# A change to a kernel

A Trainium2 kernel in Tile. Each change is traced through the code before it is run; then its result is given, and at the end why.

## The reference

~~~python
import math
import jax, jax.numpy as jnp
from jax import lax
import numpy as np
D_MODEL = 1024
BATCH = 1
SEQ = 512
DEPTH = 1
D_MIX = D_MODEL
D_SSM = D_MIX // 2
D_FNO = D_MIX - D_SSM
SSM_GROUP = 16
N_SSM_GROUPS = D_SSM // SSM_GROUP
SSM_STATE = 64
N_FOURIER_GROUPS = 4
FOURIER_GROUP = D_FNO // N_FOURIER_GROUPS
DT_MIN = 1e-3
DT_MAX = 1e-1
PEER_HEADS = 8
PEER_NKEYS = 128
PEER_EXPERTS = PEER_NKEYS * PEER_NKEYS
PEER_TOPK = 16
PEER_QDIM = 256
PEER_HALF = PEER_QDIM // 2
PEER_BLOCK = 128
RMS_EPS = 1e-6
kernel_name = "hybrid_s5_fnet_peer_encoder_block"
def rmsnorm(x, g):
    xf = x.astype(jnp.float32)
    y = xf * lax.rsqrt(jnp.mean(xf * xf, axis=-1, keepdims=True) + RMS_EPS)
    return (y * g.astype(jnp.float32)).astype(x.dtype)
def _ssm_combine(e_i, e_j):
    a_i, b_i = e_i
    a_j, b_j = e_j
    return a_j * a_i, a_j * b_i + b_j
def s5_scan(u, a_re, a_im, log_step, b_re, b_im, c_re, c_im, reverse):
    f32 = jnp.float32
    lam = lax.complex(a_re.astype(f32), a_im.astype(f32))
    step = jnp.exp(log_step.astype(f32))[:, None]
    lam_bar = jnp.exp(lam * step)
    b = lax.complex(b_re.astype(f32), b_im.astype(f32))
    b_bar = ((lam_bar - 1.0) / lam)[..., None] * b
    c = lax.complex(c_re.astype(f32), c_im.astype(f32))
    bu = jnp.einsum("gpc,bsgc->bsgp", b_bar, u.astype(jnp.complex64))
    a = jnp.broadcast_to(lam_bar, (1, u.shape[1]) + lam_bar.shape)
    _, states = lax.associative_scan(_ssm_combine, (a, bu), axis=1, reverse=reverse)
    return jnp.einsum("gcp,bsgp->bsgc", c, states).real
def token_mixer(h, w_in, ssm_a_re, ssm_a_im, ssm_log_step, ssm_b_re, ssm_b_im,
                ssm_c_re, ssm_c_im, ssm_d, w_glu, w_fourier, w_out):
    bsz, seq, _ = h.shape
    f32 = jnp.float32
    z = h @ w_in
    u = z[..., :D_SSM].astype(f32).reshape(bsz, seq, N_SSM_GROUPS, SSM_GROUP)
    y = (s5_scan(u, ssm_a_re[0], ssm_a_im[0], ssm_log_step[0], ssm_b_re[0], ssm_b_im[0],
                 ssm_c_re[0], ssm_c_im[0], reverse=False)
         + s5_scan(u, ssm_a_re[1], ssm_a_im[1], ssm_log_step[1], ssm_b_re[1], ssm_b_im[1],
                   ssm_c_re[1], ssm_c_im[1], reverse=True)
         + ssm_d.astype(f32) * u)
    y = jax.nn.gelu(y.reshape(bsz, seq, D_SSM), approximate=False)
    y_ssm = (y * jax.nn.sigmoid(y @ w_glu.astype(f32))).astype(h.dtype)
    f = z[..., D_SSM:].astype(f32).reshape(bsz, seq, N_FOURIER_GROUPS, FOURIER_GROUP)
    f = jnp.fft.fft2(f, axes=(1, 3), norm="ortho").real.astype(h.dtype)
    y_fno = jnp.einsum("bsgc,gcd->bsgd", f, w_fourier).reshape(bsz, seq, D_FNO)
    return jnp.concatenate([y_ssm, y_fno], axis=-1) @ w_out
def peer_ffn(h, w_query, sub_keys, expert_u, expert_v):
    bsz, seq, d = h.shape
    tokens = h.reshape(-1, PEER_BLOCK, d)
    def block(xb):
        t = xb.shape[0]
        q = (xb @ w_query).reshape(t, PEER_HEADS, 2, PEER_HALF)
        scores = jnp.einsum("thpd,hpkd->thpk", q, sub_keys).astype(jnp.float32)
        s_val, s_idx = lax.top_k(scores, PEER_TOPK)
        cand = s_val[:, :, 0, :, None] + s_val[:, :, 1, None, :]
        cand_idx = s_idx[:, :, 0, :, None] * PEER_NKEYS + s_idx[:, :, 1, None, :]
        n_cand = PEER_TOPK * PEER_TOPK
        top_val, top_pos = lax.top_k(cand.reshape(t, PEER_HEADS, n_cand), PEER_TOPK)
        expert_idx = jnp.take_along_axis(cand_idx.reshape(t, PEER_HEADS, n_cand), top_pos, axis=-1)
        gate = jax.nn.softmax(top_val, axis=-1)
        u_sel = expert_u[expert_idx]
        v_sel = expert_v[expert_idx]
        pre = jnp.einsum("thkd,td->thk", u_sel, xb).astype(jnp.float32)
        act = (jax.nn.gelu(pre, approximate=False) * gate).astype(xb.dtype)
        return jnp.einsum("thk,thkd->td", act, v_sel)
    return lax.map(block, tokens).reshape(bsz, seq, d)
def setup_inputs(seed: int = 0) -> dict:
    key = jax.random.key(seed)
    ks = jax.random.split(key, 20)
    nrm = jax.random.normal
    G, P, Cg = N_SSM_GROUPS, SSM_STATE, SSM_GROUP
    n_idx = jnp.arange(P, dtype=jnp.float32)
    x = nrm(ks[0], (BATCH, SEQ, D_MODEL), jnp.float32)
    norm1_g = 1.0 + 0.02 * nrm(ks[1], (DEPTH, D_MODEL), jnp.float32)
    w_in = nrm(ks[2], (DEPTH, D_MODEL, D_MIX), jnp.float32) * D_MODEL ** -0.5
    ssm_a_re = -0.5 + 0.01 * nrm(ks[3], (DEPTH, 2, G, P), jnp.float32)
    ssm_a_im = math.pi * n_idx + 0.01 * nrm(ks[4], (DEPTH, 2, G, P), jnp.float32)
    ssm_log_step = jax.random.uniform(ks[5], (DEPTH, 2, G), jnp.float32,
                                      math.log(DT_MIN), math.log(DT_MAX))
    b_scale = (2.0 * Cg) ** -0.5
    ssm_b_re = nrm(ks[6], (DEPTH, 2, G, P, Cg), jnp.float32) * b_scale
    ssm_b_im = nrm(ks[7], (DEPTH, 2, G, P, Cg), jnp.float32) * b_scale
    c_scale = P ** -0.5
    ssm_c_re = nrm(ks[8], (DEPTH, 2, G, Cg, P), jnp.float32) * c_scale
    ssm_c_im = nrm(ks[9], (DEPTH, 2, G, Cg, P), jnp.float32) * c_scale
    ssm_d = nrm(ks[10], (DEPTH, G, Cg), jnp.float32)
    w_glu = nrm(ks[11], (DEPTH, D_SSM, D_SSM), jnp.float32) * D_SSM ** -0.5
    w_fourier = nrm(ks[12], (DEPTH, N_FOURIER_GROUPS, FOURIER_GROUP, FOURIER_GROUP),
                    jnp.float32) * FOURIER_GROUP ** -0.5
    w_out = nrm(ks[13], (DEPTH, D_MIX, D_MODEL), jnp.float32) * D_MIX ** -0.5
    norm2_g = 1.0 + 0.02 * nrm(ks[14], (DEPTH, D_MODEL), jnp.float32)
    w_query = nrm(ks[15], (DEPTH, D_MODEL, PEER_HEADS * PEER_QDIM), jnp.float32) * D_MODEL ** -0.5
    sub_keys = nrm(ks[16], (DEPTH, PEER_HEADS, 2, PEER_NKEYS, PEER_HALF), jnp.float32) * PEER_HALF ** -0.5
    expert_u = nrm(ks[17], (DEPTH, PEER_EXPERTS, D_MODEL), jnp.float32) * D_MODEL ** -0.5
    expert_v = nrm(ks[18], (DEPTH, PEER_EXPERTS, D_MODEL), jnp.float32) * PEER_HEADS ** -0.5
    final_g = 1.0 + 0.02 * nrm(ks[19], (D_MODEL,), jnp.float32)
    return {"x": x, "norm1_g": norm1_g, "w_in": w_in, "ssm_a_re": ssm_a_re,
            "ssm_a_im": ssm_a_im, "ssm_log_step": ssm_log_step, "ssm_b_re": ssm_b_re,
            "ssm_b_im": ssm_b_im, "ssm_c_re": ssm_c_re, "ssm_c_im": ssm_c_im,
            "ssm_d": ssm_d, "w_glu": w_glu, "w_fourier": w_fourier, "w_out": w_out,
            "norm2_g": norm2_g, "w_query": w_query, "sub_keys": sub_keys,
            "expert_u": expert_u, "expert_v": expert_v, "final_g": final_g}
def reference(x, norm1_g, w_in, ssm_a_re, ssm_a_im, ssm_log_step, ssm_b_re, ssm_b_im,
              ssm_c_re, ssm_c_im, ssm_d, w_glu, w_fourier, w_out, norm2_g, w_query,
              sub_keys, expert_u, expert_v, final_g):
    for layer in range(DEPTH):
        h = rmsnorm(x, norm1_g[layer])
        x = x + token_mixer(h, w_in[layer], ssm_a_re[layer], ssm_a_im[layer],
                            ssm_log_step[layer], ssm_b_re[layer], ssm_b_im[layer],
                            ssm_c_re[layer], ssm_c_im[layer], ssm_d[layer], w_glu[layer],
                            w_fourier[layer], w_out[layer])
        h = rmsnorm(x, norm2_g[layer])
        x = x + peer_ffn(h, w_query[layer], sub_keys[layer], expert_u[layer], expert_v[layer])
    return rmsnorm(x, final_g)
_drawn_inputs = setup_inputs
def setup_inputs(seed=0):
    import zlib
    import numpy as np
    out = dict(_drawn_inputs(seed))
    spreads = {}
    factors = {'norm1_g': 2.806,
     'ssm_a_re': 64.0,
     'final_g': 8.041,
     'ssm_b_re': 2.685,
     'ssm_b_im': 2.727,
     'ssm_c_re': 2.715,
     'ssm_c_im': 2.677,
     'norm2_g': 4.136}
    for name, (base, spread) in spreads.items():
        noise = np.random.default_rng([zlib.crc32(name.encode()), seed]).standard_normal(out[name].shape)
        drawn = base * np.exp(spread * noise) if base else spread * noise
        out[name] = __import__('jax').numpy.asarray(drawn.astype(out[name].dtype))
    for name, factor in factors.items():
        out[name] = (out[name] * factor).astype(out[name].dtype)
    return out
~~~

## The kernel

This version passes the check below. Parts that the changes do not touch are left out, as marked.

~~~python
import math
from contextlib import ExitStack
import numpy as np
import concourse.bass as bass
import concourse.tile as tile
from concourse import mybir
from concourse.masks import make_identity
FT = mybir.dt.float32
FR = mybir.dt.float32r
I32 = mybir.dt.int32
U32 = mybir.dt.uint32
AF = mybir.ActivationFunctionType
OP = mybir.AluOpType
AX = mybir.AxisListType
S, D = 512, 1024
NT = S // 128
KD = D // 128
NGRP, PST, CG = 32, 64, 16
TC = 8
NCH = S // TC
HEADS, TOPK = 8, 16
# ... lines 22 to 24 left out
NDENSE = 3
# ... lines 26 to 29 left out
NROW, AHEAD = 8, 5
# ... lines 31 to 38 left out
def bc(ap, shape):
    return ap.to_broadcast(shape)
def build(ctx, tc, A, dbg=None, stop=None):
    nc = tc.nc
    ve, se, ge, te = nc.vector, nc.scalar, nc.gpsimd, nc.tensor
    consts = ctx.enter_context(tc.tile_pool(name="consts", bufs=1))
    keep = ctx.enter_context(tc.tile_pool(name="keep", bufs=1))
    blk = ctx.enter_context(tc.tile_pool(name="blk", bufs=2))
    psum = ctx.enter_context(tc.tile_pool(name="psum", bufs=2, space=bass.MemoryType.PSUM))
    dram = ctx.enter_context(tc.tile_pool(name="dram", bufs=1, space=bass.MemoryType.DRAM))
    def bank(tag, bufs):
        return psum.tile([128, 512], FT, tag=tag, bufs=bufs, name=tag)
    def acc_bank():
        return bank("acc", 4)
    def mm_bank():
        return bank("mm", 2)
# ... lines 55 to 57 left out
        te.matmul(ps, lhsT=ah, rhs=bh, start=first, stop=False)
        te.matmul(ps, lhsT=ah, rhs=bl, start=False, stop=False)
        te.matmul(ps, lhsT=al, rhs=bh, start=False, stop=last)
    pace = [None]
    def split(raw, shape, hi, lo, eng=None):
# ... lines 63 to 68 left out
    ident = consts.tile([128, 128], FT, name="ident")
    make_identity(nc, ident)
    eps = consts.tile([128, 1], FT, name="eps")
# ... lines 72 to 75 left out
    ov = A["out"].rearrange("(k j) d -> j k d", j=TC)
    def load_x(pool):
        x = [pool.tile([128, D], FT, name=f"x{i}") for i in range(NT)]
        for i in range(NT):
# ... lines 80 to 82 left out
    def rstd_of(ss):
        r = keep.tile([128, 1], FT, tag="rstd", bufs=4, name="rstd")
        se.activation(r, ss, AF.Sqrt, bias=eps, scale=1.0 / D)
        ve.reciprocal(r, r)
        return r
    def sumsq(xt):
        ss = keep.tile([128, 1], FT, tag="ss", bufs=4, name="ss")
        scr = blk.tile([128, D], mybir.dt.bfloat16, tag="scr", bufs=1, name="scr")
        se.activation(scr, xt, AF.Square, accum_out=ss)
        return ss
    def row(pool, name, tag=None, bufs=1):
        t = pool.tile([128, D], FT, name=name, tag=tag or name, bufs=bufs)
        nc.sync.dma_start(t, bass.AP(tensor=A[name].tensor, offset=A[name].offset, ap=[[0, 128], [1, D]]))
        return t
    def normed(xt, out, g):
        r = rstd_of(sumsq(xt))
        ve.scalar_tensor_tensor(out, xt, r, g, op0=OP.mult, op1=OP.mult)
    def turned_parts(t, hi, lo, i, bank=misc_bank):
        cs = slice(i * 128, (i + 1) * 128)
        pss = []
        for k in range(0, KD, 4):
            ps = bank()
            for a in range(4):
                te.transpose(ps[:, a * 128:(a + 1) * 128], t[:, (k + a) * 128:(k + a + 1) * 128], ident)
            pss.append(ps[:, :].rearrange("p (k t) -> p k t", k=4))
        for k, src in zip(range(0, KD, 4), pss):
            se.activation(hi[:, k:k + 4, cs], src, AF.Copy)
            ve.tensor_tensor(lo[:, k:k + 4, cs], src, hi[:, k:k + 4, cs].bitcast(FT), OP.subtract)
    left = ExitStack()
    ygp = left.enter_context(tc.tile_pool(name="ygp", bufs=1))
    fpl = left.enter_context(tc.tile_pool(name="fT", bufs=1))
    s5 = ExitStack()
    sc = s5.enter_context(tc.tile_pool(name="s5c", bufs=1, side="right"))
# ... lines 116 to 128 stand in the diff
    kd = dram.tile([8, CG, 4, (2 * TC - 1) * CG], FT, name="kd")
    def load(pool, name, shape, src=None, queue=None):
        t = pool.tile(shape, FT, name=name)
# ... lines 132 to 138 stand in the diff
    def w_parts(raw, eng=None):
        h, l = (blk.tile([128, 1024], FR, tag=t, bufs=2, name=t) for t in ("whi", "wlo"))
        split(raw, None, h, l, eng)
        return [t.rearrange("p (k c) -> p k c", k=KD) for t in (h, l)]
    def zT(ps, w, ts=slice(0, S)):
        h, l = w
        for k in range(KD):
            mm3(ps[:, ts], h[:, k], l[:, k], hTh[:, k, ts], hTl[:, k, ts], k == 0, k == KD - 1)
    def z_ssm(q, ps):
        se.activation(zc[q], ps, AF.Copy)
        nc.scalar.dma_start(zd[q].rearrange("j r k -> r j k"), zc[q].rearrange("r (j k) -> r j k", j=TC)[:, ::-1])
    def cmul(pool, ore, oim, ar, ai, br, bi, shape, conj_b=False, neg_im=False, eng=None):
        e = eng or ve
        t1, t2 = (pool.tile(shape, FT, tag=f"{'gm' if eng else 'cm'}{c}", name=f"cm{c}") for c in (1, 2))
        e.tensor_tensor(t1, ar, br, OP.mult)
        e.tensor_tensor(ore, ai, bi, OP.mult)
        e.tensor_tensor(ore, t1, ore, OP.add if conj_b else OP.subtract)
        e.tensor_tensor(t2, ai, br, OP.mult)
        e.tensor_tensor(oim, ar, bi, OP.mult)
        if neg_im:
            flat = (lambda t: t.rearrange("p g n c -> p (g n c)")) if len(shape) == 4 else (lambda t: t)
            ve.scalar_tensor_tensor(flat(oim), flat(t2), -1.0, flat(oim), op0=OP.mult, op1=OP.subtract)
        else:
# ... lines 162 to 172 stand in the diff
            nc.sync.dma_start(xt[h * 64:(h + 1) * 64], xv[2 * i + h])
        return xt
    xt = [load_tile(0)]
    g1 = row(sw, "norm1_g", tag="winT", bufs=2)
    xt.append(load_tile(1))
    raws = [w_raw(0)]
    xt.append(load_tile(2))
    raws.append(w_raw(1))
    xt.append(load_tile(3))
    G = NGRP
    step = sp.tile([128, G], FT, name="step")
    se.activation(step, lst, AF.Exp)
    dre = sp.tile([128, G], FT, name="dre")
    ve.tensor_tensor(dre, are, step, OP.mult)
    NA = 7
    ang = sp.tile([128, NA, G], FT, name="ang")
    ve.tensor_tensor(ang[:, 0], aim, step, OP.mult)
    for m in range(6):
        ve.tensor_scalar(ang[:, 1 + m], ang[:, 0], float(TC * 2 ** m), None, op0=OP.mult)
    rnd = sp.tile([128, NA, G], FT, name="rnd")
    ve.tensor_scalar(rnd, ang, 1.0 / (2 * math.pi), MAGIC, op0=OP.mult, op1=OP.add)
    ve.tensor_scalar(rnd, rnd, MAGIC, None, op0=OP.subtract)
    for c in (C1, C2, C3):
        ve.scalar_tensor_tensor(ang, rnd, -c, ang, op0=OP.mult, op1=OP.add)
    ve.tensor_scalar(ang, ang, PI_LO, -PI_LO, op0=OP.min, op1=OP.max)
    r1 = sp.tile([128, G], FT, name="r1")
    se.activation(r1, dre, AF.Exp)
    r8 = sc.tile([128, G], FT, name="r8")
    se.activation(r8, dre, AF.Exp, scale=float(TC))
    csn = sp.tile([128, 2, NA, G], FT, name="csn")
    cang = sp.tile([128, NA, G], FT, name="cang")
    ve.scalar_tensor_tensor(cang, ang, -1.0, ang, op0=OP.mult, op1=OP.max)
# ... lines 205 to 218 stand in the diff
    cim = load(sp, "ssm_c_im", [128, NGRP, CG])
# ... lines 220 to 273 stand in the diff
    for m in range(6):
        for c in range(2):
            ge.tensor_copy(rot[:, c, :, 2 ** m], csn[:, c, 1 + m])
    def turns(m, gs, eng):
        n = 2 ** m
# ... lines 279 to 302 stand in the diff
        shp = [128, GQ, TC + 1, CG]
        pvq = pv[:, :, :, gs].rearrange("p c n g -> p c g n")
        cmul(sw, v[:, 0], v[:, 1], bc(ck[:, 0, gs, None, :], shp), bc(ck[:, 1, gs, None, :], shp),
             bc(pvq[:, 0, :, :, None], shp), bc(pvq[:, 1, :, :, None], shp), shp, neg_im=True)
        bb = bbs[n % 2]
        for c, t in ((0, bre), (1, bim)):
            se.activation(bb[0:64, c, :, 0:16], t[0:64, gs], AF.Copy)
            se.activation(bb[64:128, c, :, 32:48], t[64:128, gs], AF.Copy)
        win = sw.tile([128, 2, GQ, TC, CG], FT, name="win")
        shp = [128, GQ, TC, CG]
        piq = pi[:, :, :, gs].rearrange("p c n g -> p c g n")
# ... lines 314 to 322 stand in the diff
            ps = mm_bank()
            for a in range(2):
                o = ps[:48, a * 256:a * 256 + (TC + 1) * CG]
                for c in range(2):
                    te.matmul(o, lhsT=bb[:, c, a2 + a], rhs=v[:, c, a2 + a].rearrange("p n c -> p (n c)"),
                              start=c == 0, stop=c == 1)
# ... lines 329 to 357 stand in the diff
        for g in range(GQ):
# ... lines 359 to 364 stand in the diff
        ve.memset(btv[:, :, :, 0:1], 0.0)
        cmul(sw, btv[:, 0, :, 1:], btv[:, 1, :, 1:], bv[:, 0], bv[:, 1], rot[:, 0, gs], rot[:, 1, gs], shp, conj_b=True)
        st = sw.tile([128, 2, GQ * W], FT, name="st")
        for c in range(2):
            ve.tensor_tensor_scan(st[:, c], rc.rearrange("p g w -> p (g w)"), bt[:, c], 0.0, OP.mult, OP.add)
        stv = st.rearrange("p c (g w) -> p c g w", w=W)[:, :, :, :NCH]
        sx = sw.tile([128, 2, GQ, NCH], FT, name="sx", bufs=2)
        rq = [rot[:, c, gs] for c in range(2)]
        ta, tb = (sw.tile(shp, FT, tag=f"cm{c}", name=f"cm{c}") for c in (1, 2))
        for c, oper in ((0, OP.subtract), (1, OP.add)):
            ve.tensor_tensor(ta, stv[:, c], rq[0], OP.mult)
# ... lines 376 to 384 stand in the diff
            te.matmul(o, lhsT=toep[:, g], rhs=u[:, g], start=True, stop=False)
            for c in range(2):
                te.matmul(o, lhsT=v[:, c, g, 1:].rearrange("p n c -> p (n c)"), rhs=sx[:, c, g], start=False, stop=c == 1)
# ... lines 388 to 406 stand in the diff
        ash = fp.tile([128, 4, 2, 128], FR, tag="ash", name="ash")
        asl = fp.tile([128, 4, 2, 128], FR, tag="asl", name="asl")
        for c in range(2):
            ps = acc_bank()
            te.matmul(ps, lhsT=dch[:, c * 128:(c + 1) * 128], rhs=wf.rearrange("q g d -> q (g d)"), start=True, stop=True)
            psv = ps[:, :].rearrange("p (g d) -> p g d", g=4)
            se.activation(ash[:, :, c], psv, AF.Copy)
            ve.tensor_tensor(asl[:, :, c], psv, ash[:, :, c].bitcast(FT), OP.subtract)
        fstate["a"] = ash, asl
# ... lines 416 to 422 stand in the diff
            split(raw, None, h, l, ge)
            tab.append((h, l))
    def columns(i):
        ash, asl = fstate["a"]
        pqh = fp.tile([128, 4, 2, 128], FR, tag="pqh", name="pqh")
        pql = fp.tile([128, 4, 2, 128], FR, tag="pql", name="pql")
        for a2 in range(2):
            ps = mm_bank()
            for a in range(2):
                g = 2 * a2 + a
                cs = slice(i * 128, (i + 1) * 128)
                mm3(ps[:, a * 256:(a + 1) * 256], fT[g][0][:, cs], fT[g][1][:, cs],
                    ash[:, g].rearrange("p c d -> p (c d)"), asl[:, g].rearrange("p c d -> p (c d)"), True, True)
            dh, dl = (t[:, 2 * a2:2 * a2 + 2].rearrange("p g c d -> p (g c d)") for t in (pqh, pql))
            se.activation(dh, ps, AF.Copy)
            ve.tensor_tensor(dl, ps, dh.bitcast(FT), OP.subtract)
        fstate["pq"] = pqh, pql
    def rows(i):
        tab, (pqh, pql) = fstate["tab"], fstate["pq"]
        if i == 0:
            fstate["acc"] = [acc_bank() for _ in range(4)]
        fac = fstate["acc"]
# ... lines 445 to 466 stand in the diff
        split(raw, None, h, l, ge)
        wg.append((h, l))
    def glu_input(k, eng=None):
        h = gp.tile([128, S], FR, name=f"ygh{k}")
        l = gp.tile([128, S], FR, name=f"ygl{k}")
# ... lines 472 to 493 stand in the diff
        h, l = ((pool or blk).tile([128, 1024], FR, tag=t, bufs=4 if pool else 2, name=t) for t in ("whi", "wlo"))
# ... lines 495 to 501 stand in the diff
    fac = fstate["acc"]
    ga = [mm_bank(), mm_bank()]
    def glu(cs, ks):
        for c in cs:
            for k in ks:
                o = slice(c * 128, (c + 1) * 128)
                mm3(ga[c], wg[k][0][:, o], wg[k][1][:, o], yp[k][0], yp[k][1], k == 0, k == 3)
    glu((0, 1), range(3))
    states_out(7)
    s5.close()
    hpool = ctx.enter_context(tc.tile_pool(name="hpool", bufs=1, side="right"))
    h2h = hpool.tile([128, KD, S], FR, name="h2h")
# ... lines 514 to 520 stand in the diff
        h = fpl.tile([128, S], FR, tag=f"fTh{g}", name="mfh")
        l = fpl.tile([128, S], FR, tag=f"fTl{g}", name="mfl")
        se.activation(h, fac[g], AF.Copy)
        ve.tensor_tensor(l, fac[g], h.bitcast(FT), OP.subtract)
        mix[4 + g] = (h, l)
    wr = {k: wo_raw(k) for k in (6, 7)}
    x = load_x(hpool)
    g2 = row(ms, "norm2_g")
    wo[6] = wo_parts(wr[6], ve, ms)
    wo[7] = wo_parts(wr[7], ge, ms)
    wr = {k: wo_raw(k) for k in (0, 1)}
    def wo_part(i, k, first, last):
        cs = slice(i * 128, (i + 1) * 128)
        for f in range(2):
            fs = slice(f * 512, (f + 1) * 512)
            mm3(po[i][f], mix[k][0][:, cs], mix[k][1][:, cs], wo[k][0][:, fs], wo[k][1][:, fs], first, last)
    po = {i: [acc_bank() for _ in range(2)] for i in range(2)}
    states_end(7, fp, "ash")
    glu_input(3)
    sg = [fp.tile([128, 2, S], FT, tag=t, name="sg") for t in ("ash", "asl")]
    se.activation(sg[0][:, 0, 0:1], eps, AF.Sigmoid)
# ... lines 542 to 545 left out
    mg = [tuple(fp.tile([128, S], FR, tag=f"tb{p}{c}", name="mg") for p in "hl") for c in range(2)]
    mg2 = [fp.tile([128, 2, S], FR, tag=f"pq{p}", name="mg") for p in "hl"]
    mg += [tuple(t[:, c] for t in mg2) for c in range(2)]
    for c in range(4):
        se.activation(sg[c // 2][:, c % 2], ga[c], AF.Sigmoid)
    wo[0] = wo_parts(wr[0], ge, ms)
    wo[1] = wo_parts(wr[1], ge, ms)
    wr = {k: wo_raw(k) for k in (2, 3)}
    for c in range(4):
        ve.tensor_tensor(sg[c // 2][:, c % 2], sg[c // 2][:, c % 2], yg[c], OP.mult)
        mix[c] = mg[c]
        split(sg[c // 2][:, c % 2], None, *mix[c])
    for i, new in ((2, mm_bank), (3, misc_bank)):
        po[i] = [new() for _ in range(2)]
# ... lines 560 to 562 left out
    wo[2] = wo_parts(wr[2], ge, ms)
# ... lines 564 to 568 left out
    xn = {}
    gpool = None
    seq = [("q", c) for c in range(16)] + [("u", b) for b in KEPT]
    PA = len(seq)
    for b in range(128):
        seq.append(("v", b))
        if b + 3 in FRESH:
            seq.append(("u", b + 3))
    N = len(seq)
    st = {}
    vpool = None
    acc = None
# ... lines 581 to 588 stand in the diff
        ts = slice(n * TD // 4, (n + 1) * TD // 4)
        nc.sync.dma_start(st["g", g][:, ts], gd[g, :, ts])
    def load(p):
        kind, b = seq[p]
        st["raw", p] = raw = block_tile(p, "raw", FT)
        if kind == "v":
            nc.sync.dma_start(raw, A["expert_v"][b * 128:(b + 1) * 128])
            if b not in FRESH:
                st["p", b] = pt = vpool.tile([128, TD], FT, tag="pre", bufs=5, name="pre")
                nc.sync.dma_start(pt, pre_d[KEPT.index(b)])
            if b == 0:
                for n in range(4):
                    load_gates(0, n)
            elif 2 <= b % IG <= 5 and b // IG + 1 < 128 // IG:
                load_gates(b // IG + 1, b % IG - 2)
            return
        src = A["w_query"][:, b * 128:(b + 1) * 128].rearrange("(k p) c -> p k c", p=128) if kind == "q" else A["expert_uT"][b]
        nc.sync.dma_start(raw.rearrange("p (k c) -> p k c", k=KD), src)
    def parts(p):
        h, l = block_tile(p, "whi", FR), block_tile(p, "wlo", FR)
        split(st.pop(("raw", p)), None, h, l, ve if seq[p][0] == "v" else ge)
        st["hl", p] = h, l
    def gated(p):
        b = seq[p][1]
        pt, gb = st.pop(("p", b)), st["g", b // IG]
        ve.tensor_tensor(pt, pt, gb[:, :, b % IG], OP.mult)
# ... lines 615 to 618 left out
    def product(p):
# ... lines 620 to 622 left out
        h, l = st.pop(("hl", p))
        if kind == "v":
            ah, al = st.pop(("a", b))
            for i in range(NDENSE):
                cs = slice(i * 128, (i + 1) * 128)
# ... lines 628 to 631 left out
        n = S if kind == "q" else TD
        h, l = (t.rearrange("p (k c) -> p k c", k=KD) for t in (h, l))
        st["ps", p] = ps = mm_bank()
        for k in range(KD):
            mm3(ps[:, :n], h[:, k], l[:, k], h2h[:, k, :n], h2l[:, k, :n], k == 0, k == KD - 1)
    def early(ps):
        yield
        for p in ps:
            st["ps", p] = mm_bank()
        for n in range(2):
            ts = slice(n * 256, (n + 1) * 256)
# ... lines 643 to 646 left out
            yield
    def after(p):
        kind, b = seq[p]
        if kind == "q":
            st["qT", b] = qT = topk.tile([128, S], FT, tag="qT", bufs=2, name="qT")
            se.activation(qT, st.pop(("ps", p)), AF.Copy)
        elif kind == "u":
            pt = (vpool or gpool).tile([128, TD], FT, tag="pre", bufs=5 if vpool else 2, name="pre")
            se.activation(pt, st.pop(("ps", p))[:, :TD], AF.Gelu)
# ... lines 656 to 659 left out
    def added(i):
        for f in range(2):
            fs = slice(f * 512, (f + 1) * 512)
            ve.tensor_tensor(x[i][:, fs], po[i][f], x[i][:, fs], OP.add)
    load(0)
    load(1)
    ahead = early((0, 1))
    for i in range(NT):
        for k in range(4):
            wo_part(i, k, False, k == 3)
# ... lines 670 to 676 stand in the diff
            parts(1)
    next(ahead)
    turned_parts(xn[NT - 2], h2h, h2l, NT - 2, acc_bank)
    next(ahead)
    turned_parts(xn[NT - 1], h2h, h2l, NT - 1, acc_bank)
    next(ahead)
    left.close()
    for i in range(NT):
# ... lines 685 to 687 left out
    gpool = ctx.enter_context(tc.tile_pool(name="gpool", bufs=2))
    tk = ExitStack()
    topk = tk.enter_context(tc.tile_pool(name="topk", bufs=1))
    iota = topk.tile([128, 128], FT, name="iota")
    nc.sync.dma_start(iota, bass.AP(tensor=A["iota"].tensor, offset=A["iota"].offset, ap=[[0, 128], [1, 128]]))
# ... lines 693 to 696 left out
    val = [topk.tile([128, 16, TOPK], FT, name=f"val{i}") for i in range(NT)]
    ix = [topk.tile([128, 16, TOPK], U32, name=f"ix{i}") for i in range(NT)]
    tiles = [*range(NDENSE, NT), *range(NDENSE)]
    def best(rows):
        for k in (slice(0, 8), slice(8, 16)):
            for out, pos, src in rows:
                ve.max(out[:, k], src)
            for out, pos, src in rows:
                ve.max_index(pos[:, k], out[:, k], src)
            if k.start == 0:
                for out, pos, src in rows:
                    ve.match_replace(src, out[:, k], src, NEG)
    sel, gat, turned = {}, {}, {}
    now, due = [0], []
    def later(steps, emit):
        due.append((now[0] + steps, emit))
    def choose(i):
# ... lines 714 to 720 left out
        for dst, src in ((cand, vv), (cide, iv)):
# ... lines 722 to 734 left out
        shp = [128, HEADS, TOPK]
# ... lines 736 to 750 left out
        gs_ = topk.tile([128, HEADS], FT, tag="gs", name="gs")
# ... lines 752 to 774 left out
        ps = misc_bank()
# ... lines 776 to 794 left out
        ps = acc_bank()
# ... lines 796 to 823 left out
    def gathered(i):
        ei, gt = gat[i]
        pr = keep.tile([128, 128], FT, name="pr")
        rows = {}
# ... lines 828 to 831 left out
        def fetch(n):
            if n < len(order):
                table, m = order[n]
                rows[n] = row = gpool.tile([128, D], FT, tag="row", bufs=NROW, name="row")
# ... lines 836 to 914 left out
    nc.sync.dma_start(gf, bass.AP(tensor=A["final_g"].tensor, offset=A["final_g"].offset, ap=[[0, 128], [1, D]]))
# ... lines 916 to 921 left out
        ve.scalar_tensor_tensor(x[i], x[i], r, gf, op0=OP.mult, op1=OP.mult)
# ... lines 923 to 961 left out
def kernel(**inputs):
# ... lines 963 to 966 left out
    A = {n: nc.dram_tensor(f"in_{n}_dram", v.shape, mybir.dt.from_np(v.dtype), kind="ExternalInput").ap()
         for n, v in arr.items()}
    A["out"] = nc.dram_tensor("out_0_dram", [S, D], FT, kind="ExternalOutput").ap()
# ... lines 970 to 973 left out
~~~

## The check

Each version is built for the chip and then run in the instruction-level simulator with its race detector on. The run must end, and the outputs must be finite and agree with the reference within bounds. A version can fail by a data race, a semaphore race, a deadlock, NaN or inf, wrong values, a read of memory that it has not written, or a refusal by the build. The simulator fills memory that was never written with NaN and refuses most reads of bytes that still belong to an earlier tile. Tile gives a tile its slot at its first write; tiles of one tag take their slots in the order in which the code first writes them, while other ready work may be reordered; a deadlock over slots is found when the kernel is built.

## Change 1, to the kernel above

~~~diff
--- before.py
+++ after.py
@@ -116,13 +116,13 @@
     sw = s5.enter_context(tc.tile_pool(name="s5w", bufs=1, side="right"))
     pro = ExitStack()
     sp = pro.enter_context(tc.tile_pool(name="pro", bufs=1))
-    start = ExitStack()
-    start.enter_context(tc.manual_schedule())
+    ctx.enter_context(tc.manual_schedule())
     hs_ = ExitStack()
     hp = hs_.enter_context(tc.tile_pool(name="hT", bufs=1, side="right"))
     hTh = hp.tile([128, KD, S], FR, name="hTh")
     hTl = hp.tile([128, KD, S], FR, name="hTl")
-    zc = [ygp.tile([128, S], FT, name=f"zc{q}") for q in range(4)]
+    zpair = [ygp.tile([128, 2, S], FT, tag=f"z{q}", name=f"zc{q}") for q in range(2)]
+    zc = [zpair[q // 2][:, q % 2] for q in range(4)]
     yg = zc
     zd = dram.tile([4, TC, 128, NCH], FT, name="zd")
     yd = dram.tile([4, 128, 8, NCH], FT, name="yd")
@@ -132,7 +132,7 @@
         (queue or nc.sync).dma_start(t, A[name] if src is None else src)
         return t
     def w_raw(c):
-        raw = blk.tile([128, 1024], FT, tag="raw", bufs=2, name="raw")
+        raw = blk.tile([128, 1024], FT, tag="raw", bufs=3, name="raw")
         nc.sync.dma_start(raw.rearrange("p (k c) -> p k c", k=KD),
                           A["w_in"][:, c * 128:(c + 1) * 128].rearrange("(k p) c -> p k c", p=128))
         return raw
@@ -162,11 +162,13 @@
             e.tensor_tensor(oim, t2, oim, OP.subtract if conj_b else OP.add)
     lst = sp.tile([128, NGRP], FT, name="lst")
     ls = A["ssm_log_step"]
+    warm = consts.tile([128, 1], FT, name="warm")
+    se.activation(warm, eps, AF.Exp)
     for d in range(2):
-        nc.gpsimd.dma_start(lst[d * 64:(d + 1) * 64],
+        nc.scalar.dma_start(lst[d * 64:(d + 1) * 64],
                             bass.AP(tensor=ls.tensor, offset=ls.offset + d * NGRP, ap=[[0, 64], [1, NGRP]]))
-    aim = load(sp, "ssm_a_im", [128, NGRP], queue=nc.gpsimd)
-    are = load(sp, "ssm_a_re", [128, NGRP], queue=nc.gpsimd)
+    aim = load(sp, "ssm_a_im", [128, NGRP], queue=nc.scalar)
+    are = load(sp, "ssm_a_re", [128, NGRP], queue=nc.scalar)
     def load_tile(i):
         xt = sw.tile([128, D], FT, tag="v", bufs=3, name="xt") if i < 3 else sw.tile([128, D], FT, tag="win", name="xt")
         for h in range(2):
@@ -205,14 +207,6 @@
     ve.tensor_scalar(cang, cang, -1.0, math.pi / 2, op0=OP.mult, op1=OP.add)
     se.activation(csn[:, 1], ang, AF.Sin)
     se.activation(csn[:, 0], cang, AF.Sin)
-    zp = [acc_bank() for _ in range(4)]
-    w = []
-    for i in range(NT):
-        normed(xt[i], xt[i], g1)
-        if i < 2:
-            w.append(w_parts(raws[i], ge))
-        if i:
-            turned_parts(xt[i - 1], hTh, hTl, i - 1)
     bre = load(sc, "ssm_b_re", [128, NGRP, CG])
     bim = load(sc, "ssm_b_im", [128, NGRP, CG])
     cre = load(sp, "ssm_c_re", [128, NGRP, CG])
@@ -220,54 +214,6 @@
     raws += [w_raw(2), w_raw(3)]
     wf = load(sc, "w_fourier", [128, 4, 128], A["w_fourier"].rearrange("g q d -> q g d"))
     dch = load(sc, "dft_c", [128, 256])
-    for q in range(2):
-        zT(zp[q], w[q], slice(0, 256))
-    turned_parts(xt[3], hTh, hTl, 3)
-    for q in range(4):
-        if q < 2:
-            zT(zp[q], w[q], slice(256, 512))
-            w.append(w_parts(raws[q + 2]))
-        else:
-            zT(zp[q], w[q])
-        z_ssm(q, zp[q])
-    start.close()
-    pw = sp.tile([128, 2, TC + 1, G], FT, name="pw")
-    ve.memset(pw[:, 0, 0], 1.0)
-    ve.memset(pw[:, 1, 0], 0.0)
-    ve.tensor_tensor(pw[:, 0, 1], r1, csn[:, 0, 0], OP.mult)
-    ve.tensor_tensor(pw[:, 1, 1], r1, csn[:, 1, 0], OP.mult)
-    n = 1
-    while n < TC:
-        shp = [128, n, G]
-        cmul(sw, pw[:, 0, n + 1:2 * n + 1], pw[:, 1, n + 1:2 * n + 1], pw[:, 0, 1:n + 1], pw[:, 1, 1:n + 1],
-             bc(pw[:, 0, n:n + 1], shp), bc(pw[:, 1, n:n + 1], shp), shp)
-        n *= 2
-    kap = sp.tile([128, 2, G], FT, name="kap")
-    num = sp.tile([128, G], FT, name="num")
-    ve.tensor_scalar(num, pw[:, 0, 1], -1.0, None, op0=OP.add)
-    cmul(sw, kap[:, 0], kap[:, 1], num, pw[:, 1, 1], are, aim, [128, G], conj_b=True)
-    den = sp.tile([128, G], FT, name="den")
-    den2 = sp.tile([128, G], FT, name="den2")
-    ve.tensor_tensor(den, are, are, OP.mult)
-    ve.tensor_tensor(den2, aim, aim, OP.mult)
-    ve.tensor_tensor(den, den, den2, OP.add)
-    ve.reciprocal(den, den)
-    ve.tensor_tensor(kap, kap, bc(den[:, None, :], [128, 2, G]), OP.mult)
-    ck = sc.tile([128, 2, G, CG], FT, name="ck")
-    shp = [128, G, CG]
-    cmul(sw, ck[:, 0], ck[:, 1], cre, cim, bc(kap[:, 0, :, None], shp), bc(kap[:, 1, :, None], shp), shp)
-    pv = sc.tile([128, 2, TC + 1, G], FT, name="pv")
-    pe_ = sp.tile([128, 2, TC + 1, G], FT, name="pe_")
-    pi = sc.tile([128, 2, TC, G], FT, name="pi")
-    ve.tensor_copy(pv[0:64], pw[0:64])
-    for c in range(2):
-        ve.tensor_copy(pv[64:128, c], pw[64:128, c, ::-1])
-    shp = [128, TC + 1, G]
-    cmul(sw, pe_[:, 0], pe_[:, 1], pw[:, 0], pw[:, 1],
-         bc(csn[:, 0, 1:2], shp), bc(csn[:, 1, 1:2], shp), shp, conj_b=True)
-    for c in range(2):
-        ve.tensor_copy(pi[0:64, c], pe_[0:64, c, 0:TC])
-        ve.tensor_copy(pi[64:128, c], pe_[64:128, c, TC:0:-1])
     rot = sc.tile([128, 2, G, NCH], FT, name="rot")
     ve.memset(rot[:, 0, :, 0:1], 1.0)
     ve.memset(rot[:, 1, :, 0:1], 0.0)
@@ -279,24 +225,82 @@
         shp = [128, gs.stop - gs.start, n - 1]
         cmul(sw, rot[:, 0, gs, n + 1:2 * n], rot[:, 1, gs, n + 1:2 * n], rot[:, 0, gs, 1:n], rot[:, 1, gs, 1:n],
              bc(rot[:, 0, gs, n:n + 1], shp), bc(rot[:, 1, gs, n:n + 1], shp), shp, eng=eng)
-    for m in range(1, 5):
-        turns(m, slice(0, G), ge)
+    ck = sc.tile([128, 2, G, CG], FT, name="ck")
+    pv = sc.tile([128, 2, TC + 1, G], FT, name="pv")
+    pi = sc.tile([128, 2, TC, G], FT, name="pi")
+    def powers():
+        pw = sp.tile([128, 2, TC + 1, G], FT, name="pw")
+        ve.memset(pw[:, 0, 0], 1.0)
+        ve.memset(pw[:, 1, 0], 0.0)
+        ve.tensor_tensor(pw[:, 0, 1], r1, csn[:, 0, 0], OP.mult)
+        ve.tensor_tensor(pw[:, 1, 1], r1, csn[:, 1, 0], OP.mult)
+        n = 1
+        while n < TC:
+            shp = [128, n, G]
+            cmul(sw, pw[:, 0, n + 1:2 * n + 1], pw[:, 1, n + 1:2 * n + 1], pw[:, 0, 1:n + 1], pw[:, 1, 1:n + 1],
+                 bc(pw[:, 0, n:n + 1], shp), bc(pw[:, 1, n:n + 1], shp), shp)
+            n *= 2
+            yield
+        yield
+        kap = sp.tile([128, 2, G], FT, name="kap")
+        num = sp.tile([128, G], FT, name="num")
+        ve.tensor_scalar(num, pw[:, 0, 1], -1.0, None, op0=OP.add)
+        cmul(sw, kap[:, 0], kap[:, 1], num, pw[:, 1, 1], are, aim, [128, G], conj_b=True)
+        den = sp.tile([128, G], FT, name="den")
+        den2 = sp.tile([128, G], FT, name="den2")
+        ve.tensor_tensor(den, are, are, OP.mult)
+        ve.tensor_tensor(den2, aim, aim, OP.mult)
+        ve.tensor_tensor(den, den, den2, OP.add)
+        ve.reciprocal(den, den)
+        ve.tensor_tensor(kap, kap, bc(den[:, None, :], [128, 2, G]), OP.mult)
+        yield
+        shp = [128, G, CG]
+        cmul(sw, ck[:, 0], ck[:, 1], cre, cim, bc(kap[:, 0, :, None], shp), bc(kap[:, 1, :, None], shp), shp)
+        yield
+        pe_ = sp.tile([128, 2, TC + 1, G], FT, name="pe_")
+        ve.tensor_copy(pv[0:64], pw[0:64])
+        for c in range(2):
+            ve.tensor_copy(pv[64:128, c], pw[64:128, c, ::-1])
+        yield
+        shp = [128, TC + 1, G]
+        cmul(sw, pe_[:, 0], pe_[:, 1], pw[:, 0], pw[:, 1],
+             bc(csn[:, 0, 1:2], shp), bc(csn[:, 1, 1:2], shp), shp, conj_b=True)
+        for c in range(2):
+            ve.tensor_copy(pi[0:64, c], pe_[0:64, c, 0:TC])
+            ve.tensor_copy(pi[64:128, c], pe_[64:128, c, TC:0:-1])
+    powers = powers()
+    GQ = 4
+    W = NCH + 1
+    bbs = [sw.tile([128, 2, GQ, 48], FT, name=f"bb{n}") for n in range(2)]
+    for t in bbs:
+        ge.memset(t, 0.0)
+    zp = [acc_bank() for _ in range(4)]
+    w = []
+    for i in range(NT):
+        normed(xt[i], xt[i], g1)
+        if i < 2:
+            w.append(w_parts(raws[i], ge))
+            turns(2 * i + 1, slice(0, G), ge)
+            turns(2 * i + 2, slice(0, G), ge)
+        if i:
+            turned_parts(xt[i - 1], hTh, hTl, i - 1)
+        next(powers)
+    for q in range(2):
+        zT(zp[q], w[q], slice(0, 256))
+    turned_parts(xt[3], hTh, hTl, 3)
+    for _ in powers:
+        pass
     pro.close()
     fT = []
-    def z_fourier(g):
+    def z_fourier(g, w):
         ps = acc_bank()
-        zT(ps, w_parts(w_raw(4 + g)))
+        zT(ps, w)
         h = fpl.tile([128, S], FR, tag=f"fTh{g}", name="fTh")
         l = fpl.tile([128, S], FR, tag=f"fTl{g}", name="fTl")
         se.activation(h, ps, AF.Copy)
         ve.tensor_tensor(l, ps, h.bitcast(FT), OP.subtract)
         fT.append((h, l))
-    GQ = 4
-    W = NCH + 1
-    bbs = [sw.tile([128, 2, GQ, 48], FT, name=f"bb{n}") for n in range(2)]
-    for t in bbs:
-        ge.memset(t, 0.0)
-    s5w, s5u = {}, {}
+    s5w, s5u, s5x = {}, {}, {}
     def weights(n):
         gs = slice(n * GQ, (n + 1) * GQ)
         v = sw.tile([128, 2, GQ, TC + 1, CG], FT, name="v", bufs=3)
@@ -314,9 +318,17 @@
         cmul(sw, win[:, 0], win[:, 1], bc(bre[:, gs, None, :], shp), bc(bim[:, gs, None, :], shp),
              bc(piq[:, 0, :, :, None], shp), bc(piq[:, 1, :, :, None], shp), shp, eng=ge)
         turns(5, gs, ge)
-        rc = sw.tile([128, GQ, W], FT, name="rc", bufs=2)
-        ge.tensor_copy(rc, bc(r8[:, gs, None], [128, GQ, W]))
-        ge.memset(rc[:, :, 0:1], 0.0)
+        s5w[n] = v, win
+    def kernels(n):
+        gs = slice(n * GQ, (n + 1) * GQ)
+        v, win = s5w[n]
+        bb = bbs[n % 2]
+        winT = sw.tile([128, 2, GQ, 128], FT, name="winT", bufs=2)
+        for c in range(2):
+            ps = mm_bank()
+            for a in range(GQ):
+                te.transpose(ps[:, a * 128:(a + 1) * 128], win[:, c, a].rearrange("p n c -> p (n c)"), ident)
+            se.activation(winT[:, c].rearrange("p g n -> p (g n)"), ps, AF.Copy)
         kf = sw.tile([48, GQ, (TC + 1) * CG], FT, name="kf")
         kb0 = sw.tile([16, GQ, CG], FT, name="kb0")
         for a2 in range(0, GQ, 2):
@@ -329,29 +341,27 @@
             pv2 = ps[:, :].rearrange("p (a n) -> p a n", a=2)
             se.activation(kf[:, a2:a2 + 2], pv2[:48, :, 0:(TC + 1) * CG], AF.Copy)
             se.activation(kb0[:, a2:a2 + 2], pv2[32:48, :, TC * CG:(TC + 1) * CG], AF.Copy)
+        rc = sw.tile([128, GQ, W], FT, name="rc", bufs=2)
+        se.activation(rc, bc(r8[:, gs, None], [128, GQ, W]), AF.Copy)
+        ge.memset(rc[:, :, 0:1], 0.0)
         ve.tensor_tensor(kf[0:16, :, 0:CG], kf[0:16, :, 0:CG], kb0, OP.add)
-        nc.scalar.dma_start(kd[n, :, :, (TC - 1) * CG:], kf[0:16, :, 0:TC * CG])
-        nc.scalar.dma_start(kd[n, :, :, 0:(TC - 1) * CG], kf[32:48, :, CG:TC * CG])
-        winT = sw.tile([128, 2, GQ, 128], FT, name="winT", bufs=2)
-        for c in range(2):
-            ps = mm_bank()
-            for a in range(GQ):
-                te.transpose(ps[:, a * 128:(a + 1) * 128], win[:, c, a].rearrange("p n c -> p (n c)"), ident)
-            se.activation(winT[:, c].rearrange("p g n -> p (g n)"), ps, AF.Copy)
+        nc.sync.dma_start(kd[n, :, :, 0:(TC - 1) * CG], kf[32:48, :, CG:TC * CG])
+        nc.sync.dma_start(kd[n, :, :, (TC - 1) * CG:], kf[0:16, :, 0:TC * CG])
+        s5w[n] = v, rc, winT
+    def toeplitz(n):
         toep = sw.tile([128, GQ, TC * CG], FT, name="toep", bufs=2)
         for g in range(GQ):
             src = kd[n, :, g]
-            nc.scalar.dma_start(toep[:, g], bass.AP(tensor=src.tensor, offset=src.offset,
-                                                    ap=[[CG, TC], [GQ * (2 * TC - 1) * CG, CG], [1, TC * CG]]))
-        s5w[n] = v, rc, winT, toep
-    s5x = {}
+            nc.sync.dma_start(toep[:, g], bass.AP(tensor=src.tensor, offset=src.offset,
+                                                  ap=[[CG, TC], [GQ * (2 * TC - 1) * CG, CG], [1, TC * CG]]))
+        s5w[n] += (toep,)
+    def inputs(q):
+        us = s5u[q] = sw.tile([128, 8, NCH], FT, name="us", bufs=2)
+        nc.sync.dma_start(us, zd[q].rearrange("j (c g) k -> (j c) g k", g=8))
     def states_in(n):
         gs = slice(n * GQ, (n + 1) * GQ)
         q, go = n // 2, n % 2 * GQ
-        v, rc, winT, toep = s5w.pop(n)
-        if not go:
-            us = s5u[q] = sw.tile([128, 8, NCH], FT, name="us", bufs=2)
-            nc.scalar.dma_start(us, zd[q].rearrange("j (c g) k -> (j c) g k", g=8))
+        winT = s5w[n][2]
         u = s5u[q][:, go:go + GQ]
         b = misc_bank()
         bv = b[:, :].rearrange("p (c g k) -> p c g k", c=2, g=GQ)
@@ -359,6 +369,11 @@
             for c in range(2):
                 te.matmul(bv[0:64, c, g], lhsT=winT[:, c, g, 0:64], rhs=u[:, g], start=True, stop=True)
                 te.matmul(bv[64:128, c, g], lhsT=winT[:, c, g, 64:128], rhs=u[:, g, ::-1], start=True, stop=True)
+        s5x[n] = bv, u
+    def scan(n):
+        gs = slice(n * GQ, (n + 1) * GQ)
+        bv, u = s5x[n]
+        rc = s5w[n][1]
         shp = [128, GQ, NCH]
         bt = sw.tile([128, 2, GQ * W], FT, name="bt", bufs=2)
         btv = bt.rearrange("p c (g w) -> p c g w", w=W)
@@ -376,9 +391,11 @@
             ve.tensor_tensor(tb, stv[:, 1 - c], rq[1], OP.mult)
             ve.tensor_tensor(sx[0:64, c], ta[0:64], tb[0:64], oper)
             ve.tensor_tensor(sx[64:128, c, :, ::-1], ta[64:128], tb[64:128], oper)
-        s5x[n] = q, go, v, toep, u, sx
+        s5x[n] = u, sx
     def states_out(n):
-        q, go, v, toep, u, sx = s5x.pop(n)
+        q, go = n // 2, n % 2 * GQ
+        u, sx = s5x.pop(n)
+        v, rc, winT, toep = s5w.pop(n)
         py = misc_bank()
         for g in range(GQ):
             o = py[:, g * NCH:(g + 1) * NCH]
@@ -388,19 +405,14 @@
         ys = sw.tile([128, GQ, NCH], FT, name="ys", bufs=2)
         se.activation(ys.rearrange("p g k -> p (g k)"), py[:, :GQ * NCH], AF.Copy)
         nc.scalar.dma_start(yd[q, :, go:go + GQ], ys)
-        s5x[n] = q, go
     def states_end(n, pool=sw, tag="yT"):
-        q, go = s5x.pop(n)
+        q, go = n // 2, n % 2 * GQ
         if go:
             yT = pool.tile([128, S], FT, tag=tag, name="yT")
-            nc.scalar.dma_start(yT.rearrange("r (i k) -> r i k", i=TC), yd[q].rearrange("(i c) g k -> (c g) i k", i=TC))
+            nc.sync.dma_start(yT.rearrange("r (i k) -> r i k", i=TC), yd[q].rearrange("(i c) g k -> (c g) i k", i=TC))
             ve.scalar_tensor_tensor(yT, zc[q], ssd[:, q:q + 1], yT, op0=OP.mult, op1=OP.add)
             se.activation(yg[q], yT, AF.Gelu)
             dump(f"yg{q}", yg[q])
-    def states(n):
-        states_in(n)
-        states_out(n)
-        states_end(n)
     fp = left.enter_context(tc.tile_pool(name="fo", bufs=1))
     fstate = {}
     def fourier_weights():
@@ -416,7 +428,7 @@
     def tables(i):
         tab = fstate["tab"] = []
         for c in range(2):
-            raw = blk.tile([128, 512], FT, tag="raw", bufs=2, name="raw")
+            raw = blk.tile([128, 512], FT, tag="raw", bufs=3, name="raw")
             nc.sync.dma_start(raw, A["dft_t"][c, i * 128:(i + 1) * 128])
             h = fp.tile([128, 512], FR, tag=f"tbh{c}", name="tbh")
             l = fp.tile([128, 512], FR, tag=f"tbl{c}", name="tbl")
@@ -445,22 +457,42 @@
         for g in range(4):
             for c in range(2):
                 mm3(fac[g], pqh[:, g, c], pql[:, g, c], tab[c][0], tab[c][1], i == 0 and c == 0, i == NT - 1 and c == 1)
-    def fourier(i):
-        tables(i)
-        columns(i)
-        rows(i)
     weights(0)
+    inputs(0)
+    for q in range(4):
+        if q < 2:
+            zT(zp[q], w[q], slice(256, 512))
+            w.append(w_parts(raws[q + 2], ge))
+        else:
+            zT(zp[q], w[q])
+        z_ssm(q, zp[q])
+    raws = [w_raw(4), w_raw(5)]
+    kernels(0)
     weights(1)
-    states(0)
-    for g in range(4):
-        z_fourier(g)
-        weights(2 + g)
-        states(1 + g)
+    w = w_parts(raws[0], ge)
+    toeplitz(0)
+    states_in(0)
+    for n in range(4):
+        scan(n)
+        kernels(n + 1)
+        if n < 2:
+            raws.append(w_raw(6 + n))
+        z_fourier(n, w)
+        if n < 3:
+            w = w_parts(raws[n + 1], ge)
+        if n % 2:
+            inputs(n // 2 + 1)
+        toeplitz(n + 1)
+        states_out(n)
+        states_in(n + 1)
+        weights(n + 2)
+        if n:
+            states_end(n - 1)
     hs_.close()
     gp = left.enter_context(tc.tile_pool(name="glu", bufs=1))
     wg, yp, mix = [], [], {}
     def glu_weights(k):
-        raw = blk.tile([128, 512], FT, tag="raw", bufs=2, name="raw")
+        raw = blk.tile([128, 512], FT, tag="raw", bufs=3, name="raw")
         nc.sync.dma_start(raw, A["w_glu"][k * 128:(k + 1) * 128])
         h = gp.tile([128, 512], FR, name=f"wgh{k}")
         l = gp.tile([128, 512], FR, name=f"wgl{k}")
@@ -472,22 +504,30 @@
         split(yg[k], None, h, l, eng)
         yp.append((h, l))
     fourier_weights()
-    weights(6)
-    states(5)
-    for k in range(4):
-        glu_weights(k)
-    fourier(0)
-    weights(7)
-    glu_input(0, ge)
-    glu_input(1, ge)
-    states(6)
-    fourier(1)
-    glu_input(2, ge)
-    fourier(2)
-    tables(3)
-    ctx.enter_context(tc.manual_schedule())
+    tables(0)
+    for n in range(4, 7):
+        scan(n)
+        kernels(n + 1)
+        columns(n - 4)
+        if n == 5:
+            inputs(3)
+        toeplitz(n + 1)
+        rows(n - 4)
+        states_out(n)
+        states_in(n + 1)
+        if n + 2 < 8:
+            weights(n + 2)
+        tables(n - 3)
+        states_end(n - 1)
+        if n < 6:
+            glu_weights(2 * n - 8)
+            glu_weights(2 * n - 7)
+        else:
+            glu_input(0, ge)
+            glu_input(1, ge)
+            glu_input(2, ge)
     def wo_raw(k):
-        raw = blk.tile([128, 1024], FT, tag="raw", bufs=2, name="raw")
+        raw = blk.tile([128, 1024], FT, tag="raw", bufs=3, name="raw")
         nc.sync.dma_start(raw, A["w_out"][k * 128:(k + 1) * 128])
         return raw
     def wo_parts(raw, eng, pool=None):
@@ -495,7 +535,7 @@
         split(raw, None, h, l, eng)
         return h, l
     columns(3)
-    states_in(7)
+    scan(7)
     wr = {k: wo_raw(k) for k in (4, 5)}
     wo = {k: wo_parts(wr[k], ge) for k in (4, 5)}
     rows(3)
@@ -514,7 +554,6 @@
     h2l = hpool.tile([128, KD, S], FR, name="h2l")
     hnat = hpool.tile([128, D], FT, name="hnat")
     ms = left.enter_context(tc.tile_pool(name="ms", bufs=1))
-    wp = left.enter_context(tc.tile_pool(name="xn", bufs=2))
     ga += [misc_bank(), misc_bank()]
     glu((2, 3), range(3))
     for g in range(4):
@@ -581,8 +620,8 @@
     credit = [0.0]
     first = 0
     def block_tile(p, tag, dt):
-        own = p % 3 == 2
-        return (gpool if own else blk).tile([128, 1024], dt, tag=tag, bufs=1 if own else 2, name=tag)
+        own = p % 3 == 2 and tag != "raw"
+        return (gpool if own else blk).tile([128, 1024], dt, tag=tag, bufs=3 if tag == "raw" else 1 if own else 2, name=tag)
     def load_gates(g, n):
         if n == 0:
             st["g", g] = vpool.tile([128, TD, IG], FT, tag="gb", bufs=2, name="gb")
@@ -670,7 +709,7 @@
             if i > 1 and k == 1:
                 turned_parts(xn[i - 2], h2h, h2l, i - 2, acc_bank)
         added(i)
-        xn[i] = hnat if i >= NDENSE else wp.tile([128, D], FT, tag="xn", name="xn")
+        xn[i] = hnat if i >= NDENSE else ygp.tile([128, D], FT, tag=f"z{i % 2}", name="xn")
         normed(x[i], xn[i], g2)
         if i == 1:
             parts(0)
~~~

### Trace

**Step 1. Inventory, in diff order.**
- Schedule: `start` goes, and `ctx.enter_context(tc.manual_schedule())` now covers the rest of the kernel.
- `zc[q]` become halves of two `zpair` tiles, tags `z0` and `z1`.
- `raw` in `blk` goes from 2 to 3 slots, in every user of the tag.
- The small loads of `lst`, `aim` and `are` move to the scalar queue, after a new `warm` activation.
- The norm loop, first-half `zT` and power math move below the `rot` setup. `powers` becomes a generator, and `turns` 1 to 4 sit inside the norm loop.
- The q loop with `z_ssm` moves far down. `bbs` moves up.
- `weights` is cut into `weights`, `kernels` and `toeplitz`. `states_in` is cut into `inputs`, `states_in` and `scan`.
- `kd`, `toep`, `us` and `yT` DMAs move to the sync queue.
- `z_fourier` takes its parts as an argument. New software-pipelined loops cover n = 0..3 and 4..6.
- The `xn` pool is dropped, and `xn` uses tags `z0`/`z1` of `ygp`. `block_tile` keeps `raw` in `blk`.

**Step 2. `zpair`.** `[128, 2, 512]` fp32 is 4096 B per partition, twice 4096 B, against four tiles of 2048 B before. `zc[q] = zpair[q // 2][:, q % 2]` gives a `[128, 512]` view, which `z_ssm` splits as `(j k)` with j = 8. The shapes agree.

**Step 3. The generator.** `while n < TC` yields at n = 1, 2, 4, and the bare `yield` is the fourth. Four `next(powers)` calls stop there. `for _ in powers: pass` runs kap, ck, pv, pe_ and pi before `pro.close()`. `weights(0)` reads `ck`, `pv` and `pi` after that, so each is written first.

**Step 4. `rot`.** i = 0 runs `turns(1)` and `turns(2)`; i = 1 runs `turns(3)` and `turns(4)`. Powers 2^m for m < 6 are copied from `csn` earlier, and `turns(5, gs, ge)` stays in `weights`. Entries 1..31 exist before it extends them to 63.

**Step 5. `raw` at the start.** Could the fourth tile block? `raws += [w_raw(2), w_raw(3)]` now precedes `w.append(w_parts(raws[i], ge))`. With three slots, the DMA for raw 3 needs slot 0, released by the split of raw 0 on gpsimd. Behind it on the sync queue are `wf` and `dch`. The split of raw 0 needs raw 0 (queued earlier), free `whi`/`wlo` slots, and gpsimd's `rot` copies and `bbs` memsets, which need only `csn` or nothing. With order kept per engine there is no cycle. If the manual schedule placed instructions in one global order this would be a slot deadlock, but no printed line shows that. It stays a lesser risk.

**Step 6. The `zd` chain.** Who writes `zd[0]` before `us` reads it? The only writer is in `z_ssm`: `nc.scalar.dma_start(zd[q].rearrange(...), zc[q]...)`. Its old call stood in the block deleted before `start.close()`. Its one new call is in the q loop. The new text reads:
`weights(0)`
`inputs(0)`
`for q in range(4): ... z_ssm(q, zp[q])`.
`inputs` is a plain function with no `yield`, so calling it emits `nc.sync.dma_start(us, zd[q].rearrange("j (c g) k -> (j c) g k", g=8))` at once, with q = 0. Even `zT(zp[0], w[0], slice(256, 512))`, the second half of that product, is emitted afterwards. The dependency tracker sees a read of `zd` with no earlier write, so it can give no read-after-write wait. At most the later write waits for the read. The load therefore takes DRAM bytes that nothing has written, on every schedule.

**Step 7. Is `us[0]` refreshed?** `inputs` is next called as `inputs(n // 2 + 1)` at n = 1 and n = 3, giving q = 1 and 2, and `inputs(3)` at n = 5. Nothing reloads q = 0. `states_in(0)` takes `u = s5u[q][:, go:go + GQ]` from it, and `states_out(0)` and `states_out(1)` use it too. The other three loads follow all `z_ssm` calls, and their full DMA completion can be waited for in the normal way.

**Step 8. S5 slots, three trips.**
- `v`, 3 slots: x0, x1, x2, then v0, v1, v2. `weights(3)` at n = 1 takes v0's slot after `states_out(0)`; `weights(7)` at n = 5 takes v4's after `states_out(4)`.
- `win`, 1 slot: `weights(n + 2)` follows `kernels(n + 1)`, its last reader.
- `winT`, `rc`, `toep`, 2 slots: index n + 1 displaces n − 1, whose `states_in`, `scan` and `states_out` are already emitted.
- `us`, 2 slots: `inputs(2)` at n = 3 follows `states_out(1)`.
These rotations have no backward wait.

**Step 9. PSUM.** The bank of `states_in(n + 1)` is held to `scan(n + 1)`, and `py` of `states_out(n)` comes before it. `scan(7)` precedes `ga += [misc_bank(), misc_bank()]`. `z_fourier` takes acc banks after `z_ssm` has emptied `zp`, and `rows(0)` takes four after that. The `misc_bank` count is in left-out lines; with 4 + 2 others, two banks remain and suffice here.

**Step 10. `kd`.** Both writes and the `toep` reads share the sync queue. The Trainium skill's DMA page says one queue does not order a dependent DMA; a completion wait does. `kernels(n)` is emitted before `toeplitz(n)`, so the tracker has the write to wait on. This is the order that `zd[0]` lacks.

**Step 11. `xn`.** `xn[2]` takes tag `z0` from `xn[0]`, whose `turned_parts` is emitted at i = 2, k = 1, before it. The last printed reads of `yg` lie in the gate products earlier. `[128, D]` is 4096 B, matching the slot.

**Step 12. Weighing.** The early `inputs(0)` is certain: the first load of scan inputs reads a DRAM tile never written. If the read were let through, NaN would spread through the matmul, so NaN is the next most likely report. The `raw` order of step 5 is only a possibility. The forecast is a failure by reading unwritten memory.

Verdict before the run: it reads memory that it has not written, or goes out of bounds (chance of passing: 4 in 100).

### Result

The version produced NaN or inf.

~~~text
NonfiniteError: zd_102 has 65536 nan elements, 100%
~~~

## Trying a fix

Step 6 found it: `inputs(0)` precedes every `z_ssm`. `zd_102` is the tile `zd`; 65536 is 8 × 128 × 64, all of `zd[0]`, hence 100%. The load must follow `z_ssm(0, zp[0])` and precede `states_in(0)`. The other `inputs` calls already follow their writes.

~~~diff
--- before.py
+++ after.py
@@ -459,5 +459,4 @@
                 mm3(fac[g], pqh[:, g, c], pql[:, g, c], tab[c][0], tab[c][1], i == 0 and c == 0, i == NT - 1 and c == 1)
     weights(0)
-    inputs(0)
     for q in range(4):
         if q < 2:
@@ -468,4 +467,5 @@
         z_ssm(q, zp[q])
     raws = [w_raw(4), w_raw(5)]
+    inputs(0)
     kernels(0)
     weights(1)
~~~

All four `z_ssm` calls now precede the load, so it gets a wait on the write of `zd[0]`. The first `us` tile takes a free slot and no space is added. On the sync queue the load follows raws 4 and 5, whose slots depend on splits that never need `us`, so no cycle appears. The build already passed. A later race or wrong value hidden by the early stop is the remaining risk, and the traced rotations show none. Chance of passing: 89 in 100.

The patched version passed the check.

The run confirms that the patched version builds and passes with `inputs(0)` behind the q loop; it was not run on a chip. The patch cures the fault and keeps the hoist out of `states_in`. `us` needs only `zd[0]`, so the call could also stand in the loop right after `z_ssm(0, zp[0])`, which was not tried.

## Why change 1 failed

The deciding rule is Tile's: it orders accesses from the history that it has traced, so a read traced before its only writer gets no read-after-write wait. The check's NaN fill then makes the missing wait visible.

In the original kernel the `us` load stood in `states_in`, first called after every `z_ssm`, and that order of calls protected it.

A chip would be harmed too: the load takes whatever bytes that DRAM holds, and nothing reloads `us` for q = 0, so the scan inputs would be wrong (not run).

The trace in hindsight. The forecast was right about the cause, an unwritten `zd[0]` that is read. It surfaced as a NaN report on `zd` itself, not as a refused read. Step 12 ranked NaN second and expected it to "spread through the matmul", while the message names the source of the load and no matmul result. Steps 6 and 7 decided the case, and the run of the patched version bears them out.

The patched version keeps the `raw` order of step 5, the slot rotations of step 8 and the `xn` tags of step 11, so the slot-deadlock doubt is settled for this build. Step 5 left the ordering of the manual schedule open, and step 9 rested in part on the left-out `misc_bank` lines.

To carry over. When a load is hoisted out of a consumer for software pipelining, list the call that writes its DRAM source and check that this call is traced before the load, for the first index outside the loop as well. Tile supplies no wait for a write it has not yet seen.
